# A change to a kernel

A Trainium2 kernel in raw Bass. Each change is traced through the code before it is run; then its result is given, and at the end why.

## The inputs

From the reference program:

~~~python
D_MODEL = 1024
BATCH = 1
SEQ = 512
DEPTH = 1
DEC_BATCH = 8
DEC_SEQ = 4
PAST_LEN = 4096
PAGE_SIZE = 128
HEAD_DIM = 64
MIX_WIDTH = D_MODEL
ML_WIDTH = D_MODEL // 4
ML_HEADS = ML_WIDTH // HEAD_DIM
ML_CHUNK = 64
LRU_WIDTH = D_MODEL // 4
LRU_BLOCKS = LRU_WIDTH // HEAD_DIM
LRU_C = 8.0
CONV_W = 4
NSA_WIDTH = MIX_WIDTH - ML_WIDTH - LRU_WIDTH
NSA_HEADS = NSA_WIDTH // HEAD_DIM
NSA_KV_HEADS = 2
NSA_REP = NSA_HEADS // NSA_KV_HEADS
NSA_KV_WIDTH = NSA_KV_HEADS * HEAD_DIM
CMP_BLK = 32
CMP_HID = 2 * HEAD_DIM
SLC_BLK = 64
N_SEL = 16
WINDOW = 512
WIN_QBLK = 128
SEL_QBLK = 128
FORCE_BONUS = 100.0
XA_HEADS = 4
XA_HEAD_DIM = 128
XA_INNER = XA_HEADS * XA_HEAD_DIM
N_MEM = 256
N_GROUPS = 4
EXP_PER_GROUP = 4
N_EXPERTS = N_GROUPS * EXP_PER_GROUP
EXP_FF = 256
TOP_FINE = 2
EPS = 1e-6
NEG = -1e30
IN_NAMES = ('ml_q', 'ml_k', 'ml_v', 'ml_o', 'ml_i', 'ml_f', 'lru_x', 'lru_g', 'nsa_q', 'k_cmp', 'v_cmp', 'k_slc', 'v_slc', 'k_win', 'v_win', 'nsa_gate')
~~~

The reference program's inputs, by name, type and shape:

~~~text
x_prompt: float32 [1, 512, 1024]
x_sample: float32 [8, 4, 1024]
cache_nsa_kv: float32 [1, 320, 128, 4, 2, 64]
state_nsa_win: float32 [1, 8, 512, 2, 2, 64]
state_mlstm_C: float32 [1, 8, 4, 64, 64]
state_mlstm_n: float32 [1, 8, 4, 64]
state_mlstm_m: float32 [1, 8, 4]
state_rglru_h: float32 [1, 8, 256]
state_rglru_conv: float32 [1, 8, 3, 256]
cache_mem_kv: float32 [1, 8, 256, 2, 4, 128]
page_table: int32 [8, 32]
mem_prompt: float32 [1, 256, 1024]
norm_mix: float32 [1, 1024]
w_in: float32 [1, 1024, 2848]
ml_i_bias: float32 [1, 4]
ml_f_bias: float32 [1, 4]
conv_w: float32 [1, 4, 256]
conv_b: float32 [1, 256]
lru_wa: float32 [1, 4, 64, 64]
lru_ba: float32 [1, 256]
lru_wx: float32 [1, 4, 64, 64]
lru_bx: float32 [1, 256]
lru_lambda: float32 [1, 256]
phi_w1: float32 [1, 2, 2048, 128]
phi_b1: float32 [1, 2, 128]
phi_w2: float32 [1, 2, 128, 64]
cmp_pos: float32 [1, 2, 32, 64]
mix_norm: float32 [1, 1024]
w_out: float32 [1, 1024, 1024]
norm_xa: float32 [1, 1024]
norm_mem: float32 [1, 1024]
xa_wq: float32 [1, 1024, 512]
xa_wkv: float32 [1, 1024, 1024]
xa_wo: float32 [1, 512, 1024]
norm_ffn: float32 [1, 1024]
router_gw: float32 [1, 1024, 4]
router_gb: float32 [1, 4]
router_ew: float32 [1, 1024, 16]
router_eb: float32 [1, 16]
exp_w_gate: float32 [1, 16, 1024, 256]
exp_w_up: float32 [1, 16, 1024, 256]
exp_w_down: float32 [1, 16, 256, 1024]
final_norm: float32 [1024]
~~~

## The kernel

This version passes the check below. Parts that the changes do not touch are left out, as marked.

~~~python
from contextlib import ExitStack
import numpy as np
import concourse.bass as bass
from concourse import mybir
F32 = mybir.dt.float32
I32 = mybir.dt.int32
F32R = mybir.dt.float32r
ALU = mybir.AluOpType
ACT = mybir.ActivationFunctionType
AX = mybir.AxisListType.X
P = 128
D = 1024
KT = D // P
TP = 512
NB, ST = 8, 4
TS = NB * ST
NT = TP + TS
QT = TP // P
# ... lines 19 to 27 left out
XH, XD, NM = 4, 128, 256
# ... lines 29 to 32 left out
NPR = NSL // 2
LOADS = [0, 1, 2]
# ... lines 35 to 38 left out
HALF = NT // 2
EPS = 1e-6
NEG = -1e30
RING = 4
# ... lines 43 to 46 left out
V_MIX, V_XA, V_MEM, V_FFN, V_FIN, V_Y, V_CW, V_CB, V_BA, V_BX, V_LAM, V_PB, V_END = \
# ... lines 48 to 57 left out
        NCST = _at
    CONST[_name] = (_at, _n)
    _at += _n
NCONST = _at
# ... lines 62 to 129 left out
    def __init__(self, eng, sem, base=0):
        self.eng, self.sem, self.base, self.n = eng, sem, base, 0
    def step(self, ins):
        self.n += 1
        ins.then_inc(self.sem, 1)
        self.eng.wait_ge(self.sem, self.base + self.n)
# ... lines 136 to 147 left out
def build(nc, I, O, K):
    with ExitStack() as ctx:
        sem = Semaphores(nc)
        def sb(name, shape, dt=F32):
            return ctx.enter_context(nc.sbuf_tensor(name, shape, dt))
        bank = [ctx.enter_context(nc.psum_tensor(f"bank{n}", [P, 512], F32)) for n in range(8)]
        gemm_big, gemm_small = bank[0:2], bank[2:4]
        work = bank[4:8]
        cst = sb("cst", [P, NCST])
        vecT = sb("vecT", [P, V_END])
        xT = sb("xT", [P, KT, NT])
        ring = sb("ring", [P, RING, KT, P])
        yT = sb("yT", [P, KT, NT])
        memtok = sb("memtok", [P, 2, 2 * XH * XD])
        def const(name, rows=P):
            o, n = CONST[name]
            return cst[0:rows, o:o + n]
        ident = const("ident")
        w_loaded = [sem(f"w_loaded{u}") for u in range(RING)]
        w_high, w_split = sem("w_high"), [sem(f"w_split{p}") for p in range(2)]
        w_done = [sem(f"w_done{p}") for p in range(2)]
        out_taken = [sem(f"out_taken{p}") for p in range(2)]
        stage, first, dmas = {}, RING, 0
# ... lines 171 to 174 left out
        def slot_free(sp, name, it, u):
            sp.wait_ge(w_done[u % 2], stage[name][0] // 2 + 2 * it + u // 2 - 1)
        def split(dve, x, high, low, high_sem, n):
            dve.tensor_copy(high, x).then_inc(high_sem, 1)
            dve.wait_ge(high_sem, n)
            return dve.tensor_tensor(low, x, high.bitcast(F32), ALU.subtract)
# ... lines 181 to 201 left out
        def halves(par, width=NT):
            if width <= TP:
                return [(gemm_big[par][:, 0:width], 0)]
            return [(gemm_big[par][:, 0:HALF], 0), (gemm_small[par][:, 0:HALF], HALF)]
        def product(pe, outs, w, x, start, stop):
            (w_hi, w_lo), (x_hi, x_lo) = w, x
            for m, (a, c) in enumerate(((w_lo, x_hi), (w_hi, x_lo), (w_hi, x_hi))):
                for out, at in outs:
                    mm = pe.matmul(out, a, c[:, at:at + out.shape[1]], start=start and m == 0, stop=stop and m == 2)
            return mm
        def pe_gemm(pe, name, n_tiles, kts, rhs, parts, x_before, width=NT, between=None):
            o2 = stage[name][0] // 2
            with pe.Fori(0, n_tiles // RING) as it:
                for u in range(RING):
                    par = u % 2
                    if between and u == 1:
                        between(it)
                    pe.wait_ge(w_split[par], it * 2 + (o2 + u // 2 + 1))
                    pe.wait_ge(out_taken[par], it * 2 + (o2 + u // 2))
                    for k in range(kts):
                        pe.wait_ge(x_split, x_before + k + 1)
                        mm = product(pe, halves(par, width), [x[:, par, k, :] for x in parts], rhs(k),
                                     k == 0, k == kts - 1)
                    mm.then_inc(w_done[par], 1)
        def output_here(eng, name, it, u):
            eng.wait_ge(w_done[u % 2], it * 2 + stage[name][0] // 2 + u // 2 + 1)
        def act_copy(act, dst, par, n=NT):
# ... lines 229 to 231 left out
        def dve_copy(dve, dst, par, n=NT):
# ... lines 233 to 240 left out
        std_ready, rstd_ready, norm_ready = sem("std_ready"), sem("rstd_ready"), sem("norm_ready")
        sums = work[2:4]
        spare = sb("spare", [1, 8])
        stdt = sb("stdt", [P, NT])
        def norm_act(act, k, x, out, width=NT, after=None):
            for t in range(KT):
                if after:
                    act.wait_ge(out_taken[t % 2], stage[after][0] // 2 + t // 2 + 1)
                act.activation(out[:, t, 0:width], x[:, t, 0:width], ACT.Square).then_inc(sq_ready, 1)
        def norm_root(act, k, width=NT):
            act.wait_ge(ss_ready, k + 1)
            if k:
                act.wait_ge(norm_ready, KT * k)
            w = min(width, HALF)
            if width > HALF:
                act.activation(stdt[:, HALF:NT], sums[1][:, 0:HALF], ACT.Sqrt, bias=const("eps"), scale=1.0 / D)
            act.activation(stdt[:, 0:w], sums[0][:, 0:w], ACT.Sqrt, bias=const("eps"),
                           scale=1.0 / D).then_inc(std_ready, 1)
        def norm_high(act, k, out, parts, width=NT):
            for t in range(KT):
                act.wait_ge(norm_ready, KT * k + t + 1)
                act.activation(parts[0][:, t, 0:width], out[:, t, 0:width], ACT.Copy).then_inc(x_high, 1)
        def norm_pe(pe, k, out, width=NT):
            w = min(width, HALF)
            if k:
                pe.wait_ge(std_ready, k)
            for t in range(KT):
                pe.wait_ge(sq_ready, KT * k + t + 1)
                ends = dict(start=(t == 0), stop=(t == KT - 1))
                if width > HALF:
                    pe.matmul(sums[1][:, 0:HALF], const("ones"), out[:, t, HALF:NT], **ends)
                mm = pe.matmul(sums[0][:, 0:w], const("ones"), out[:, t, 0:w], **ends)
            mm.then_inc(ss_ready, 1)
# ... lines 274 to 281 left out
        x_high, x_split, x_cuts = sem("x_high"), sem("x_split"), [0]
        def split_x(dve, x, parts, tiles_, width=NT):
# ... lines 284 to 287 left out
        def norm_split(dve, k, x, gain, out, parts, width=NT):
            before = x_cuts[0]
            dve.wait_ge(std_ready, k + 1)
            dve.reciprocal(stdt[:, 0:width], stdt[:, 0:width]).then_inc(rstd_ready, 1)
            dve.wait_ge(rstd_ready, k + 1)
            for t in range(KT + 2):
                if t < KT:
                    dve.scalar_tensor_tensor(out=out[:, t, 0:width], in0=x[:, t, 0:width],
                                             scalar=vecT[:, gain + t:gain + t + 1], in1=stdt[:, 0:width],
                                             op0=ALU.mult, op1=ALU.mult).then_inc(norm_ready, 1)
                if t >= 2:
                    dve.wait_ge(x_high, before + t - 1)
                    dve.tensor_tensor(parts[1][:, t - 2, 0:width], out[:, t - 2, 0:width],
                                      parts[0][:, t - 2, 0:width].bitcast(F32), ALU.subtract).then_inc(x_split, 1)
            x_cuts[0] += KT
# ... lines 303 to 305 left out
        def store(eng, dst, src, scattered=False):
# ... lines 307 to 334 left out
            turned, turned_out = sem("turned"), sem("turned_out")
# ... lines 336 to 488 left out
        def s4(name, shape):
            return state.enter_context(nc.sbuf_tensor(name, shape, F32))
# ... lines 491 to 551 left out
        with ExitStack() as c3:
            def t3(name, shape):
                return c3.enter_context(nc.sbuf_tensor(name, shape, F32))
# ... lines 555 to 703 left out
                    def step(x, t):
                        return x[:, :, TP:NT].rearrange("p k (b t) -> p k b t", t=ST)[:, :, :, t]
# ... lines 706 to 724 left out
        with ExitStack() as c4:
            def t4(name, shape):
                return c4.enter_context(nc.sbuf_tensor(name, shape, F32))
# ... lines 728 to 1105 left out
        with ExitStack() as c5:
            def t5(name, shape):
                return c5.enter_context(nc.sbuf_tensor(name, shape, F32))
# ... lines 1109 to 1219 left out
        with ExitStack() as c6:
            def t6(name, shape):
                return c6.enter_context(nc.sbuf_tensor(name, shape, F32))
# ... lines 1223 to 1390 left out
        with ExitStack() as c7:
            def t7(name, shape, dt=F32):
                return c7.enter_context(nc.sbuf_tensor(name, shape, dt))
            R = 32
# ... lines 1395 to 1481 left out
            with nc.Block() as block:
# ... lines 1483 to 1601 left out
                    def turn(b, h):
                        bank_ = (gemm_small[0], gemm_big[0])[h]
                        for i in range(4):
                            mm = pe.transpose(bank_[:, P * i:P * i + P], ss[:, h, P * i:P * i + P], ident)
                        mm.then_inc(pt_mm, 1)
# ... lines 1607 to 1687 left out
                def _(act):
# ... lines 1689 to 1725 left out
                    for b in range(NB):
                        more = b + 1 < NB
                        ahead = range(AHEAD) if b + 2 < NB else ()
                        for n in range(1, NKT):
# ... lines 1730 to 1732 left out
                            if n == 4:
                                act.wait_ge(m_ready, b * 2 + 1)
                                act.activation(sw[:, :], sw[:, :], ACT.Exp, bias=gm[:, 9:10], accum_out=gm[:, 7:8])
                                act.activation(sn[:, 1, :], sn[:, 1, :], ACT.Exp, bias=gm[0:R, 9:10],
                                               accum_out=st[:, 7:8]).then_inc(e_ready, 1)
# ... lines 1738 to 1752 left out
                def _(dve):
# ... lines 1754 to 1822 left out
                    def turned(b, n):
                        dve.wait_ge(pt_mm, b * 3 + n + 1)
                        dve.wait_ge(o_mm, b * NO + NO)
                        if n == 0:
                            dve.tensor_copy(PT0[:, 0:P + R], work[0][:, 0:P + R])
                            dve.tensor_copy(PT0[0:TS, P + R:P + 3 * R], work[0][0:TS, P + R:P + 3 * R])\
                                .then_inc(pt_out, 1)
                        else:
                            dve.tensor_copy(PTs[:, 0, :], gemm_small[0][:, :]).then_inc(pt_out, 1)
# ... lines 1832 to 1902 left out
        def tile_of(x, it, u):
            return x[:, bass.ds(it * RING + u, 1), :].rearrange("p a n -> p (a n)")
        NR, NQ = 4 + NE, QT + 1
        rb = ctx.enter_context(nc.sbuf_tensor("rb", [P, NR], F32))
# ... lines 1907 to 1916 stand in the diff
            ox = yT[:, 0:XH, :]
            heads = cross.enter_context(nc.sbuf_tensor("heads", [P, KT * 16 + D], F32))
            hstd = stdt[0:16, :]
            heads_here, spread_here = sem("heads_here"), sem("spread_here")
            hsq, hss, hsd, hinv, hspread, y_norm = (
                sem(f"head_{n}") for n in ("sq", "sum", "std", "inv", "spread", "norm"))
            with nc.Block() as block:
                @block.sync
                def _(sp):
                    sp.dma_start(heads[:, 0:KT * 16], K["heads"][:, 0:KT * 16]).then_inc(heads_here, 16)
                    sp.dma_start(heads[0:16, KT * 16:], K["heads"][0:16, KT * 16:]).then_inc(spread_here, 16)
                    w = I["w_out"][0]
                    for n in range(8):
# ... lines 1930 to 1933 left out
                        sp.dma_start(ring[:, u, 0:4, :], w[0:512, cols_].rearrange("(k p) n -> p k n", p=P))\
                            .then_inc(w_loaded[u], 16)
# ... lines 1936 to 1966 left out
                def _(act):
# ... lines 1968 to 1970 left out
                    for i in range(2):
                        ins = act.activation(hstd[:, HALF * i:HALF * i + HALF], work[i][0:16, 0:HALF], ACT.Sqrt,
                                             bias=const("eps", 16), scale=1.0 / HD)
# ... lines 1974 to 1981 left out
                def _(dve):
# ... lines 1983 to 1988 left out
                    for k in range(KT + 2):
                        if k < KT:
                            dve.wait_ge(hspread, k + 1)
                            for i in range(2):
                                half = slice(HALF * i, HALF * i + HALF)
# ... lines 1994 to 2019 left out
            with ExitStack() as c9:
                def t9(name, shape):
                    return c9.enter_context(nc.sbuf_tensor(name, shape, F32))
                XS = XD ** -0.5
# ... lines 2024 to 2042 left out
                xk_mm, xk_out, xs_mm, xs_max, xp_exp, xd, xt_mm, xt_out, xv_mm, xo_out, chain9 = (
# ... lines 2044 to 2048 left out
                with nc.Block() as block:
# ... lines 2050 to 2063 left out
                    def _(pe):
# ... lines 2065 to 2106 left out
                        def turn(b):
                            pe.wait_ge(kx_here[b % KX], 16 * (b // KX + 1))
                            if b:
                                pe.wait_ge(sk_out, 2 * b)
                            for i in range(2):
                                for h in (2 * i, 2 * i + 1):
                                    for c in range(2):
                                        at = NM * (h % 2) + P * c
                                        mm = pe.transpose(work[i][:, at:at + P], kx[:, b % KX, c, P * h:P * h + P], ident)
                                mm.then_inc(sk_mm, 1)
                        turn(0)
                        for b in range(NB):
# ... lines 2119 to 2121 left out
                            for h in range(XH):
                                at = TS * (XH * b + h)
# ... lines 2124 to 2133 left out
                        for i in range(2):
                            for b in range(4 * i, 4 * i + 4):
                                for c in range(2):
                                    for h in range(XH):
                                        at = P * (b - 4 * i)
# ... lines 2139 to 2148 left out
                    def _(act):
                        def weights(n):
# ... lines 2151 to 2153 left out
                            act.activation(Px[:, n % 2, :], work[n % 4][:, 0:NM], ACT.Exp, bias=sx[:, n % 4, 1:2],
                                           scale=XS, accum_out=sx[:, n % 4, 2:3]).then_inc(xp_exp, 1)
# ... lines 2156 to 2178 left out
                        act.activation(Pm[:, :], work[2][:, 0:NM], ACT.Exp, bias=sx[:, 0, 1:2], scale=XS,
                                       accum_out=sx[:, 0, 2:3]).then_inc(sp_ready, 1)
# ... lines 2181 to 2184 left out
                    def _(dve):
# ... lines 2186 to 2220 left out
                        for i in range(2):
                            dve.wait_ge(so_mm, i + 1)
                            for b in range(4 * i, 4 * i + 4):
# ... lines 2224 to 2230 stand in the diff
            gu_here, dn_here = [sem(f"gu_here{j}") for j in range(GR)], [sem(f"dn_here{j}") for j in range(WR)]
            gate_w, up_w = (I[n][0].rearrange("e (p k) f -> e p (k f)", p=P) for n in ("exp_w_gate", "exp_w_up"))
            down_w = I["exp_w_down"][0].rearrange("e (p j) n -> e p (j n)", p=P)
            def load_gate_up(sp, to, j, e, used=None):
                for m, w in enumerate((gate_w, up_w)):
                    sp.dma_start(to[:, m, :], w[bass.ds(e, 1)].rearrange("a p n -> p (a n)"), cond=used)\
                        .then_inc(gu_here[j], 16)
            def load_down(sp, j, e, used=None):
                sp.dma_start(wdn[:, j, :], down_w[bass.ds(e, 1)].rearrange("a p n -> p (a n)"), cond=used)\
                    .then_inc(dn_here[j], 16)
# ... lines 2241 to 2295 stand in the diff
            ysl = idle[:, 0:2 * D].rearrange("p (s n) -> p s n", s=2)
            sl = idle[:, 2 * D:2 * D + 2 * FF].rearrange("p (s f) -> p s f", s=2)
            hid = idle[:, 2 * D + 2 * FF:2 * D + 4 * FF].rearrange("p (s f) -> p s f", s=2)
            hT = idle[:, 2 * D + 4 * FF:2 * D + 6 * FF].rearrange("p (s j n) -> p s j n", s=2, j=2)
            fifth = x_flat[:, 0:2 * KT * FF].rearrange("p (m n) -> p m n", m=2)
# ... lines 2301 to 2307 stand in the diff
            lg = t11("lg", [P, NQ, NR])
            gain = t11("gain", [P, D])
            a4 = t11("a4", [P, 8, NQ, 4])
            a1 = t11("a1", [P, 8, NQ])
            hots = t11("hots", [P, 3, NQ, NE])
            dst = t11("dst", [P, 2, NQ, NE])
            e1 = t11("e1", [P, 4, NE])
            late = t11("late", [P, NOV, NE])
# ... lines 2316 to 2320 left out
            of_slot = t11("of_slot", [P, 2 * NQ, NSL])
            row_slot, row_lane = t11("row_slot", [P, 2 * NQ]), t11("row_lane", [P, 2 * NQ])
            slot_tok, slot_tok_i = t11("slot_tok", [P, NPR]), t11("slot_tok_i", [P, NPR], I32)
            map_ready, map_mm, tok_ready, xn_saved = (sem(f"d_{n}") for n in ("map", "map_mm", "tok", "xn_saved"))
            row = t11("row", [P, 2, NQ])
# ... lines 2326 to 2338 stand in the diff
            f_sum, f_sq, f_std, f_out, f_chain, f_stored = (
# ... lines 2340 to 2346 stand in the diff
                    slot = LOADS[s]
                    if slot < NE:
                        return slot, None
                    if not table:
                        sp.wait_ge(late_ready, 1)
                        _, table["expert"] = nc.values_load_multi_w_load_instructions(
                            late_i[0:1, 0, 0:NOV], engines=[mybir.EngineType.SP], min_val=0, max_val=NE - 1)
                        _, table["used"] = nc.values_load_multi_w_load_instructions(
                            late_i[0:1, 1, 0:NOV], engines=[mybir.EngineType.SP], min_val=0, max_val=1)
# ... lines 2356 to 2370 stand in the diff
                        sp.wait_ge(gu_mm, n)
                        for s in range(GR, NSL):
                            if (s - GR) // 2 == n - 1:
                                load_gate_up(sp, gate_up_at(s % GR), s % GR, *filled(sp, s))
                        if n >= 2:
                            sp.wait_ge(y_mm, n - 1)
                            for s in (2 * n, 2 * n + 1):
                                load_down(sp, s % WR, *filled(sp, s))
                    for q in range(NQ):
# ... lines 2380 to 2383 left out
                        sp.dma_start(to, xn_tok[0:rows, q, :]).then_inc(f_stored, 16)
# ... lines 2385 to 2387 left out
                def _(pool):
# ... lines 2389 to 2399 left out
                    pool.wait_ge(slots_ready, 1)
                    pool.wait_ge(row_ready, 1)
                    for n in range(NPR):
                        pool.wait_ge(y_act, n + 1)
                        pool.wait_ge(y_dve, n + 1)
# ... lines 2405 to 2410 left out
                    for j in range(2):
                        pool.wait_ge(y_here[j], 16 * (NPR // 2))
                    for q in range(NQ):
                        rows = rows_of[q]
                        for k in range(2):
                            pool.indirect_dma_start(
                                gbuf[0:rows, q, k, :], None, rows_dram[:, :],
# ... lines 2418 to 2439 stand in the diff
                    H = hots[:, 2, :, :]
                    def count(out, left, right, **ends):
                        return pe.matmul(out, left, right, skip_group_check=True, **ends)
                    def hot(q0, q1, rows=P):
# ... lines 2444 to 2446 left out
                    count(rank[0:TS, QT * NE:NQ * NE], before[0:TS, 0:TS], hot(QT, NQ, TS), start=False, stop=False)
                    for back in range(1, NQ):
                        count(rank[:, back * NE:NQ * NE], ones, hot(0, NQ - back), start=False, stop=False)
                    for q in range(QT):
# ... lines 2451 to 2457 stand in the diff
                        mm = pe.matmul(work[2][:, 256:256 + NSL], of_lane[0:rows, n, :], of_slot[0:rows, n, :],
                                       start=(n == 0), stop=(n == 2 * NQ - 1))
                    mm.then_inc(map_mm, 1)
# ... lines 2461 to 2468 stand in the diff
                        mm.then_inc(xt_mm, 1)
# ... lines 2470 to 2477 stand in the diff
                        for k in range(KT):
                            for j in range(2):
                                half = slice(SL * j, SL * j + SL)
                                mm = pe.matmul(gemm_big[n % 2][half, :].rearrange("p (m f) -> p m f", m=2),
                                               XT[:, n % 2, k, half], w[j][:, :, k, :],
                                               start=(k == 0), stop=(k == KT - 1))
                        mm.then_inc(gu_mm, 1)
                    def turn_hidden(n):
                        pe.wait_ge(h_ready, n + 1)
                        if n:
                            pe.wait_ge(ht_out, n)
# ... lines 2489 to 2491 left out
                        mm.then_inc(ht_mm, 1)
                    def down(n):
                        for j in range(2):
                            pe.wait_ge(dn_here[(2 * n + j) % WR], 16 * (2 * n // WR + 1))
                        pe.wait_ge(ht_out, n + 1)
                        if n:
                            pe.wait_ge(y_act, n)
                            pe.wait_ge(y_dve, n)
                        for half in range(2):
                            for i in range(2):
                                at = D * i + 512 * half
                                for j in range(2):
                                    rows = slice(SL * j, SL * j + SL)
# ... lines 2505 to 2511 stand in the diff
                        if n:
                            turn_hidden(n - 1)
                        if n + 1 < NPR:
                            turn_slot(n + 1)
                        if n:
                            down(n - 1)
                    turn_hidden(NPR - 1)
# ... lines 2519 to 2556 stand in the diff
                    for q in range(NQ):
                        rows = rows_of[q]
                        act.wait_ge(f_sum, q + 1)
                        act.activation(gbuf[0:rows, q, 0, :], x_tok[0:rows, q, :], ACT.Square,
                                       accum_out=fin[0:rows, 0, q:q + 1]).then_inc(f_sq, 1)
                        act.wait_ge(f_sq, q + 1)
                        act.activation(fin[0:rows, 1, q:q + 1], fin[0:rows, 0, q:q + 1], ACT.Sqrt,
                                       bias=const("eps", rows), scale=1.0 / D).then_inc(f_std, 1)
# ... lines 2565 to 2576 stand in the diff
                        c.step(dve.tensor_reduce(top, x, AX, ALU.max))
                        c.step(dve.tensor_tensor(hot, x, top.unsqueeze(2).to_broadcast([P, NQ, 4]), ALU.is_equal))
                        c.step(dve.tensor_tensor(hot, hot, prio, ALU.mult))
                        c.step(dve.tensor_reduce(seen, hot, AX, ALU.max))
# ... lines 2581 to 2585 left out
                    dve.tensor_tensor(g_p, g_log, g_top.unsqueeze(2).to_broadcast([P, NQ, 4]), ALU.subtract)\
                        .then_inc(r_sub, 1)
                    dve.wait_ge(r_exp, 1)
# ... lines 2589 to 2607 left out
                    rank = work[3][:, 0:NQ * NE]
# ... lines 2609 to 2657 left out
                    dve.tensor_copy(late_i[0:1, 1, :], used_[0:1, :]).then_inc(late_ready, 1)
# ... lines 2659 to 2667 left out
                    dve.tensor_copy(slot_row[:, :], slot_at[:, :]).then_inc(slots_ready, 1)
                    dve.wait_ge(r_exp, 2)
                    w1_, w2_ = g_sum, g_top
                    c.step(dve.tensor_scalar(w1_, e2, 1.0, None, ALU.add))
                    c.step(dve.reciprocal(w1_, w1_))
                    c.step(dve.tensor_tensor(w1_, w1_, g_w, ALU.mult))
# ... lines 2674 to 2681 stand in the diff
                            .then_inc(ht_out, 1)
                    def take_y(n):
                        dve.wait_ge(y_mm, n + 1)
# ... lines 2685 to 2690 stand in the diff
                            take_hidden(n - 1)
                        dve.wait_ge(sl_ready, n + 1)
                        if n >= 2:
                            dve.wait_ge(ht_mm, n - 1)
                        dve.tensor_tensor(hid[:, n % 2, :], gemm_big[n % 2][:, FF:2 * FF], sl[:, n % 2, :], ALU.mult)\
                            .then_inc(h_ready, 1)
# ... lines 2697 to 2703 left out
                    dve.wait_ge(gain_here, 16)
# ... lines 2705 to 2734 left out
def kernel(**inputs):
# ... lines 2736 to 2749 left out
    for name, shape in _OUTS:
        outs[name] = nc.dram_tensor(f"out_{name}", shape, F32, kind="ExternalOutput").ap()
# ... lines 2752 to 2754 left out
~~~

## The check

Each version is built for the chip and then run in the instruction-level simulator with its race detector on. The run must end, and the outputs must be finite and agree with the reference within bounds. A version can fail by a data race, a semaphore race, a deadlock, NaN or inf, wrong values, a read of memory that it has not written, or a refusal by the build. The simulator fills memory that was never written with NaN and refuses most reads of bytes that still belong to an earlier tile. The race detector takes semaphore waits and drains, with what follows from them, as order. Queue order serves between TensorE's matmuls and transposes, except in the row-tile case below; on another engine it does not order a compute instruction's write after an earlier compute instruction's read, whatever the distance. It also counts as data races, when nothing orders them, two engines on one PSUM bank and 32-partition quadrant, reads included; two matmuls from different row tiles of one tiling mode into one bank and quadrant; and two Pool instructions in which different Q7 cores both read or both write the same 16 partitions, the cores being counted from each operand's start partition. A wait on an engine's compute instruction covers its earlier compute instructions. Most reads of SBUF or PSUM bytes last written under another tensor's name are refused, padding included.

## Change 1, to the kernel above

~~~diff
--- before.py
+++ after.py
@@ -1907,10 +1907,6 @@
         with ExitStack() as c8:
             nparts = [c8.enter_context(nc.sbuf_tensor(n, [P, KT, NT], F32R)) for n in ("n_high", "n_low")]
             wparts = [c8.enter_context(nc.sbuf_tensor(n, [P, 2, KT, P], F32R)) for n in ("w8_high", "w8_low")]
-            rw_ = c8.enter_context(nc.sbuf_tensor("rw_", [P, KT, NR], F32))
-            rparts = [c8.enter_context(nc.sbuf_tensor(n, [P, KT, NR], F32R)) for n in ("r_high", "r_low")]
-            r_here, rw_high, rw_split, lt_mm, lt_out = (sem(n) for n in ("r_here", "rw_high", "rw_split", "lt_mm", "lt_out"))
-            lgT = stdt[0:NR, :]
             cross = c8.enter_context(ExitStack())
             nT = cross.enter_context(nc.sbuf_tensor("nT", [P, KT, NT], F32))
             qx = cross.enter_context(nc.sbuf_tensor("qx", [P, XH, NT], F32))
@@ -2224,7 +2220,21 @@
                                 dve.tensor_copy(ox[:, :, TP + ST * b:TP + ST * b + ST],
                                                 work[i][:, P * (b - 4 * i):P * (b - 4 * i) + P].rearrange(
                                                     "p (h s) -> p h s", h=XH)[:, :, ST * b:ST * b + ST])
-            cross.close()
+        x_tok, slot_cst = sb("x_tok", [P, NQ, D]), sb("slot_cst", [P, NCONST - NCST])
+        turn_gain = sb("turn_gain", [P, KT])
+        tok_st = sb("tok_st", [P, 4, NQ])
+        rows_of = [P] * QT + [TS]
+        r_here, slot_cst_here, turn_gain_here = sem("r_here"), sem("slot_cst_here"), sem("turn_gain_here")
+        rw_scaled, lt_mm, early_mm, early_out, late_mm, x_tok_out = (
+            sem(n) for n in ("rw_scaled", "lt_mm", "tok_early_mm", "tok_early_out", "tok_late_mm", "x_tok_out"))
+        st_zero, tok_sq, tok_sum, tok_std, tok_rstd = (sem(f"tok_{n}") for n in ("zero", "sq", "sum", "std", "rstd"))
+        token_logits = work[3]
+        late_bank = [work[0], work[1], work[2], gemm_big[0], gemm_small[0]]
+        with ExitStack() as c10:
+            nparts = [c10.enter_context(nc.sbuf_tensor(n, [P, XH, NT], F32R)) for n in ("o_high", "o_low")]
+            wparts = [c10.enter_context(nc.sbuf_tensor(n, [P, 2, XH, P], F32R)) for n in ("w10_high", "w10_low")]
+            rw_ = c10.enter_context(nc.sbuf_tensor("rw_", [P, KT, NR], F32))
+            spare_sq = c10.enter_context(nc.sbuf_tensor("spare_sq", [P, 512], F32))
             WR, GR = 4, 5
             wgu = ctx.enter_context(nc.sbuf_tensor("wgu", [P, 3, 2, KT * FF], F32, side="right"))
             wdn = ctx.enter_context(nc.sbuf_tensor("wdn", [P, WR, 2 * D], F32, side="right"))
@@ -2241,55 +2251,118 @@
             with nc.Block() as block:
                 @block.sync
                 def _(sp):
-                    w = I["xa_wo"][0].rearrange("(k p) n -> p k n", p=P)
-                    for n in range(8):
-                        slot_free(sp, "xo", n // RING, n % RING)
-                        sp.dma_start(ring[:, n % RING, 0:XH, :], w[:, :, P * n:P * n + P]).then_inc(w_loaded[n % RING], 16)
                     sp.dma_start(rw_[:, :, 0:4], I["router_gw"][0].rearrange("(k p) n -> p k n", p=P))\
                         .then_inc(r_here, 16)
                     sp.dma_start(rw_[:, :, 4:NR], I["router_ew"][0].rearrange("(k p) n -> p k n", p=P))\
                         .then_inc(r_here, 16)
                     sp.dma_start(rb[:, 0:4], I["router_gb"].to_broadcast([P, 4])).then_inc(r_here, 16)
                     sp.dma_start(rb[:, 4:NR], I["router_eb"].to_broadcast([P, NE])).then_inc(r_here, 16)
+                    sp.dma_start(slot_cst[:, :], K["const"][:, NCST:NCONST]).then_inc(slot_cst_here, 16)
+                    sp.dma_start(turn_gain[:, :], I["norm_ffn"][0].rearrange("(p k) -> p k", k=KT))\
+                        .then_inc(turn_gain_here, 16)
+                    w = I["xa_wo"][0].rearrange("(k p) n -> p k n", p=P)
+                    for n in range(8):
+                        slot_free(sp, "xo", n // RING, n % RING)
+                        sp.dma_start(ring[:, n % RING, 0:XH, :], w[:, :, P * n:P * n + P]).then_inc(w_loaded[n % RING], 16)
                     for j in range(3):
                         load_gate_up(sp, wgu[:, j, :, :], j, LOADS[j])
                         load_down(sp, j, LOADS[j])
                 @block.tensor
                 def _(pe):
-                    pe_gemm(pe, "xo", 8, XH, lambda k: [x[:, k, :] for x in nparts], wparts, 4 * KT)
-                    norm_pe(pe, 3, yT)
-                    pe.wait_ge(rw_split, 1)
-                    pe.wait_ge(std_ready, 4)
-                    for k in range(KT):
-                        pe.wait_ge(x_split, 4 * KT + XH + k + 1)
-                        mm = product(pe, [(work[i][0:NR, 0:HALF], HALF * i) for i in range(2)],
-                                     [x[:, k, :] for x in rparts], [x[:, k, :] for x in nparts], k == 0, k == KT - 1)
-                    mm.then_inc(lt_mm, 1)
+                    o2 = stage["xo"][0] // 2
+                    def turn(q, bank_, tiles_, at):
+                        rows = rows_of[q]
+                        for k in tiles_:
+                            mm = pe.transpose(bank_[0:rows, P * (k - at):P * (k - at) + P],
+                                              xT[:, k, P * q:P * q + rows], ident)
+                        return mm
+                    def turn_early(q):
+                        if q >= 3:
+                            pe.wait_ge(early_out, q - 2)
+                        turn(q, work[q % 3], range(4), 0).then_inc(early_mm, 1)
+                    def logits(k):
+                        for q in range(NQ):
+                            rows = rows_of[q]
+                            mm = pe.matmul(token_logits[0:rows, NR * q:NR * q + NR], xT[:, k, P * q:P * q + rows],
+                                           rw_[:, k, :], start=(k == 0 and q == 0), stop=(k == KT - 1 and q == NQ - 1),
+                                           skip_group_check=True)
+                        return mm
+                    between = {4: (0, 1), 5: (2, 3), 6: (4,)}
+                    for n in range(8):
+                        par = n % 2
+                        pe.wait_ge(w_split[par], o2 + n // 2 + 1)
+                        pe.wait_ge(out_taken[par], o2 + n // 2)
+                        for k in range(XH):
+                            pe.wait_ge(x_split, 4 * KT + k + 1)
+                            mm = product(pe, halves(par), [x[:, par, k, :] for x in wparts], [x[:, k, :] for x in nparts],
+                                         k == 0, k == XH - 1)
+                        mm.then_inc(w_done[par], 1)
+                        if n:
+                            if n == 1:
+                                pe.wait_ge(rw_scaled, 1)
+                            pe.wait_ge(out_taken[(n - 1) % 2], o2 + (n - 1) // 2 + 1)
+                            logits(n - 1)
+                        for q in between.get(n, ()):
+                            turn_early(q)
+                    pe.wait_ge(early_out, NQ)
+                    for q in range(NQ):
+                        turn(q, late_bank[q], range(4, 7), 4)
+                    pe.wait_ge(out_taken[1], o2 + 4)
+                    for q in range(NQ):
+                        turn(q, late_bank[q], range(7, 8), 4).then_inc(late_mm, 1)
+                    logits(KT - 1).then_inc(lt_mm, 1)
                 @block.scalar
                 def _(act):
-                    norm_act(act, 3, xT, yT, after="xo")
-                    norm_root(act, 3)
-                    norm_high(act, 3, yT, nparts)
+                    act.wait_ge(st_zero, 1)
+                    act.activation(tok_st[0:1, 3, 0:1], tok_st[0:1, 3, 0:1], ACT.Sqrt)
+                    unused = yT[:, XH:KT, :].rearrange("p k n -> p (k n)")
+                    squares = [unused[:, 512 * q:512 * q + 512] for q in range(QT)] + [spare_sq]
+                    for q in range(NQ):
+                        rows = rows_of[q]
+                        act.wait_ge(early_mm, q + 1)
+                        act.activation(x_tok[0:rows, q, 0:512], work[q % 3][0:rows, :], ACT.Copy)
+                        act.activation(squares[q][0:rows, :], work[q % 3][0:rows, :], ACT.Square,
+                                       accum_out=tok_st[0:rows, 0, q:q + 1]).then_inc(early_out, 1)
+                    act.wait_ge(early_out, NQ)
+                    for q in range(NQ):
+                        rows = rows_of[q]
+                        act.wait_ge(late_mm, q + 1)
+                        act.activation(squares[q][0:rows, :], late_bank[q][0:rows, :], ACT.Square,
+                                       accum_out=tok_st[0:rows, 1, q:q + 1]).then_inc(tok_sq, 1)
+                    act.wait_ge(tok_sum, 1)
+                    act.activation(tok_st[:, 2, :], tok_st[:, 0, :], ACT.Sqrt, bias=const("eps"), scale=1.0 / D)\
+                        .then_inc(tok_std, 1)
                 @block.vector
                 def _(dve):
                     def split_xo(it, u):
                         split_weights(dve, "xo", it, u, wparts, XH)
+                    dve.memset(tok_st[:, :, :], 1.0).then_inc(st_zero, 1)
                     split_x(dve, ox, nparts, range(XH))
                     split_first(split_xo)
+                    dve.wait_ge(r_here, 64)
+                    dve.tensor_tensor(rw_[:, :, :], rw_[:, :, :],
+                                      vecT[:, V_FFN:V_FFN + KT].unsqueeze(2).to_broadcast([P, KT, NR]), ALU.mult)\
+                        .then_inc(rw_scaled, 1)
                     def take_xo(it, n):
                         output_here(dve, "xo", it, n)
                         dve_add(dve, tile_of(xT, it, n), n % 2).then_inc(out_taken[n % 2], 1)
                     split_and_take(dve, 2, split_xo, take_xo)
-                    dve.wait_ge(r_here, 64)
-                    split(dve, rw_[:, :, :], rparts[0][:, :, :], rparts[1][:, :, :], rw_high, 1).then_inc(rw_split, 1)
-                    norm_split(dve, 3, xT, V_FFN, yT, nparts)
-                    dve.wait_ge(lt_mm, 1)
-                    dve.tensor_copy(lgT[:, 0:HALF], work[0][0:NR, 0:HALF])
-                    dve.tensor_copy(lgT[:, HALF:NT], work[1][0:NR, 0:HALF]).then_inc(lt_out, 1)
+                    def take_late(q):
+                        rows = rows_of[q]
+                        dve.wait_ge(tok_sq, q + 1)
+                        dve.tensor_copy(x_tok[0:rows, q, 512:D], late_bank[q][0:rows, :]).then_inc(x_tok_out, 1)
+                    for q in range(3):
+                        take_late(q)
+                    dve.wait_ge(tok_sq, NQ)
+                    dve.tensor_tensor(tok_st[:, 0, :], tok_st[:, 0, :], tok_st[:, 1, :], ALU.add).then_inc(tok_sum, 1)
+                    take_late(3)
+                    dve.wait_ge(tok_std, 1)
+                    dve.reciprocal(tok_st[:, 3, :], tok_st[:, 2, :]).then_inc(tok_rstd, 1)
+                    take_late(4)
         with ExitStack() as c11:
             def t11(name, shape, dt=F32):
                 return c11.enter_context(nc.sbuf_tensor(name, shape, dt))
-            xn_tok, x_tok = t11("xn_tok", [P, NQ, D]), t11("x_tok", [P, NQ, D])
+            xn_tok = t11("xn_tok", [P, NQ, D])
             xs = ring[:, :, :, :].rearrange("p u k n -> p u (k n)")
             XT = memtok[:, :, :].rearrange("p s (k n) -> p s k n", k=KT)
             idle = yT[:, :, :].rearrange("p k n -> p (k n)")
@@ -2301,7 +2374,6 @@
             fourth = xn_tok[:, :, :].rearrange("p q n -> p (q n)")[:, 0:2 * KT * FF].rearrange("p (m n) -> p m n", m=2)
             def gate_up_at(j):
                 return fifth if j == WR else fourth if j == WR - 1 else wgu[:, j, :, :]
-            slot_cst = t11("slot_cst", [P, NCONST - NCST])
             def slot_const(name, rows=P):
                 o, n = CONST[name]
                 return slot_cst[0:rows, o - NCST:o - NCST + n]
@@ -2326,13 +2398,13 @@
             row_i = t11("row_i", [P, 2, NQ], I32)
             late_i = t11("late_i", [1, 2, NOV], I32)
             fin = t11("fin", [P, 3, NQ])
-            l_mm, chain11, r_exp, r_sub = (sem(f"r_{n}") for n in ("l_mm", "chain", "exp", "sub"))
-            tk_mm, tk_out, hot_ready, rank_mm, row_ready, late_ready, slots_ready = (
-                sem(f"d_{n}") for n in ("tk_mm", "tk_out", "hot", "rank", "row", "late", "slots"))
-            gain_here, slot_cst_here = sem("gain_here"), sem("slot_cst_here")
+            chain11, r_exp, r_sub = (sem(f"r_{n}") for n in ("chain", "exp", "sub"))
+            xn_ready, hot_ready, rank_mm, row_ready, late_ready, slots_ready = (
+                sem(f"d_{n}") for n in ("xn", "hot", "rank", "row", "late", "slots"))
+            gain_here = sem("gain_here")
             xs_here = [sem(f"xs_here{j}") for j in range(RING)]
-            xt_mm, xt_act, xt_dve, gu_mm, sl_ready, h_ready, ht_mm, ht_out, y_mm, y_act, y_dve = (
-                sem(f"e_{n}") for n in ("xt_mm", "xt_act", "xt_dve", "gu_mm", "sl", "h", "ht_mm", "ht_out", "y_mm",
+            xt_mm, xt_out, gu_mm, sl_ready, h_ready, ht_mm, ht_out, y_mm, y_act, y_dve = (
+                sem(f"e_{n}") for n in ("xt_mm", "xt_out", "gu_mm", "sl", "h", "ht_mm", "ht_out", "y_mm",
                                         "y_act", "y_dve"))
             y_here = [sem(f"y_here{j}") for j in range(2)]
             g_here = [sem(f"g_here{q}") for q in range(NQ)]
@@ -2340,7 +2412,6 @@
                 sem(f"f_{n}") for n in ("sum", "sq", "std", "out", "chain", "stored"))
             gbuf = wgu[:, :, :, :].rearrange("p j m n -> p (j m n)")[:, 0:2 * NQ * D].rearrange(
                 "p (q k n) -> p q k n", q=NQ, k=2)
-            rows_of = [P] * QT + [TS]
             with nc.Block() as block:
                 table = {}
                 def filled(sp, s):
@@ -2356,15 +2427,13 @@
                     return table["expert"][slot - NE], table["used"][slot - NE]
                 @block.sync
                 def _(sp):
-                    sp.dma_start(slot_cst[:, :], K["const"][:, NCST:NCONST]).then_inc(slot_cst_here, 16)
+                    load_gate_up(sp, gate_up_at(WR), WR, LOADS[WR])
                     for q in range(NQ):
-                        sp.wait_ge(tk_out, 2 * q + 2)
+                        sp.wait_ge(xn_ready, q + 1)
                         sp.dma_start(xn_dram[P * q:P * q + rows_of[q], :], xn_tok[0:rows_of[q], q, :]).then_inc(xn_saved, 16)
                     sp.wait_ge(xn_saved, 16 * NQ)
                     load_gate_up(sp, gate_up_at(WR - 1), WR - 1, *filled(sp, WR - 1))
                     load_down(sp, WR - 1, *filled(sp, WR - 1))
-                    sp.wait_ge(tk_out, 4 * NQ)
-                    load_gate_up(sp, gate_up_at(WR), WR, *filled(sp, WR))
                     sp.dma_start(gain[:, :], I["final_norm"].rearrange("(a n) -> a n", a=1).to_broadcast([P, D]))\
                         .then_inc(gain_here, 16)
                     for n in range(1, NPR):
@@ -2418,22 +2487,6 @@
                                 bass.IndirectOffsetOnAxis(ap=row_i[0:rows, k, q:q + 1], axis=0)).then_inc(g_here[q], 16)
                 @block.tensor
                 def _(pe):
-                    for q in range(NQ):
-                        n = rows_of[q]
-                        mm = pe.transpose(work[2][0:n, NR * q:NR * q + NR], lgT[:, P * q:P * q + n], ident[0:NR, 0:NR])
-                    mm.then_inc(l_mm, 1)
-                    def turn_tokens(src, n):
-                        for q in range(NQ):
-                            rows, at = rows_of[q], P * q
-                            for half in range(2):
-                                if n >= 2:
-                                    pe.wait_ge(tk_out, n - 1)
-                                for i in range(4):
-                                    mm = pe.transpose(work[n % 2][0:rows, P * i:P * i + P],
-                                                      src[:, 4 * half + i, at:at + rows], ident)
-                                mm.then_inc(tk_mm, 1)
-                                n += 1
-                    turn_tokens(yT, 0)
                     pe.wait_ge(hot_ready, 1)
                     pe.wait_ge(slot_cst_here, 16)
                     rank = work[3]
@@ -2451,7 +2504,6 @@
                         count(rank[:, NQ * NE:NQ * NE + NE], ones, hot(q, q + 1), start=False, stop=False)
                     count(rank[:, NQ * NE:NQ * NE + NE], ones[0:TS, :], hot(QT, NQ, TS), start=False, stop=True)\
                         .then_inc(rank_mm, 1)
-                    turn_tokens(xT, 2 * NQ)
                     pe.wait_ge(map_ready, 1)
                     for n in range(2 * NQ):
                         rows = rows_of[n % NQ]
@@ -2461,8 +2513,7 @@
                     def turn_slot(n):
                         pe.wait_ge(xs_here[n % RING], 16 * (n // RING + 1))
                         if n:
-                            pe.wait_ge(xt_act, n)
-                            pe.wait_ge(xt_dve, n)
+                            pe.wait_ge(xt_out, 2 * n)
                         view = xs[:, n % RING, :].rearrange("p (d k) -> p k d", k=KT)
                         for k in range(KT):
                             mm = pe.transpose(work[k // 4][:, P * (k % 4):P * (k % 4) + P], view[:, k, :], ident)
@@ -2470,8 +2521,7 @@
                     def gate_up(n):
                         for j in range(2):
                             pe.wait_ge(gu_here[(2 * n + j) % GR], 32 * ((2 * n + j) // GR + 1))
-                        pe.wait_ge(xt_act, n + 1)
-                        pe.wait_ge(xt_dve, n + 1)
+                        pe.wait_ge(xt_out, 2 * n + 2)
                         if n >= 2:
                             pe.wait_ge(h_ready, n - 1)
                         w = [gate_up_at((2 * n + j) % GR).rearrange("p m (k f) -> p m k f", k=KT) for j in range(2)]
@@ -2505,7 +2555,6 @@
                                     mm = pe.matmul(gemm_small[half][rows, :], hT[:, n % 2, i, rows],
                                                    wdn[:, (2 * n + j) % WR, at:at + 512], start=(i == 0), stop=(i == 1))
                         mm.then_inc(y_mm, 1)
-                    pe.wait_ge(tk_out, 4 * NQ)
                     turn_slot(0)
                     for n in range(NPR):
                         gate_up(n)
@@ -2519,38 +2568,26 @@
                     down(NPR - 1)
                 @block.scalar
                 def _(act):
-                    n = 0
-                    exps = 0
-                    for tok_ in (xn_tok, x_tok):
-                        for q in range(NQ):
-                            for half in range(2):
-                                act.wait_ge(tk_mm, n + 1)
-                                act.activation(tok_[0:rows_of[q], q, 512 * half:512 * half + 512],
-                                               work[n % 2][0:rows_of[q], :], ACT.Copy).then_inc(tk_out, 1)
-                                n += 1
-                                if n == 2:
-                                    act.wait_ge(r_sub, 1)
-                                    act.activation(a4[:, 1, :, :], a4[:, 1, :, :], ACT.Exp).then_inc(r_exp, 1)
-                                if n == 2 * NQ:
-                                    act.wait_ge(r_sub, 2)
-                                    act.activation(a1[:, 4, :], a1[:, 4, :], ACT.Exp).then_inc(r_exp, 1)
-                    def turned(n):
-                        act.wait_ge(xt_mm, n + 1)
-                        act.activation(XT[:, n % 2, 0:4, :], work[0][:, :].rearrange("p (k t) -> p k t", k=4), ACT.Copy)\
-                            .then_inc(xt_act, 1)
+                    act.wait_ge(r_sub, 1)
+                    act.activation(a4[:, 1, :, :], a4[:, 1, :, :], ACT.Exp).then_inc(r_exp, 1)
+                    act.wait_ge(x_tok_out, NQ)
+                    act.wait_ge(tok_rstd, 1)
+                    for q in range(NQ):
+                        rows = rows_of[q]
+                        act.activation(xn_tok[0:rows, q, :], x_tok[0:rows, q, :], ACT.Copy,
+                                       scale=tok_st[0:rows, 3, q:q + 1]).then_inc(xn_ready, 1)
+                    act.wait_ge(r_sub, 2)
+                    act.activation(a1[:, 4, :], a1[:, 4, :], ACT.Exp).then_inc(r_exp, 1)
                     def take_y(n):
                         act.wait_ge(y_mm, n + 1)
                         if n >= 2:
                             act.wait_ge(y_here[n % 2], 16 * (n // 2))
                         act.activation(ysl[:, n % 2, 0:512], gemm_small[0][:, :], ACT.Copy).then_inc(y_act, 1)
-                    turned(0)
                     for n in range(NPR):
                         act.wait_ge(gu_mm, n + 1)
                         if n >= 2:
                             act.wait_ge(h_ready, n - 1)
                         act.activation(sl[:, n % 2, :], gemm_big[n % 2][:, 0:FF], ACT.Silu).then_inc(sl_ready, 1)
-                        if n + 1 < NPR:
-                            turned(n + 1)
                         if n:
                             take_y(n - 1)
                     take_y(NPR - 1)
@@ -2565,12 +2602,16 @@
                 @block.vector
                 def _(dve):
                     c = Chain(dve, chain11)
-                    c.step(dve.memset(lg[:, :, :], 0.0))
-                    dve.wait_ge(l_mm, 1)
-                    bias = rb[:, :].unsqueeze(1)
-                    dve.tensor_tensor(lg[:, 0:QT, :], work[2][:, 0:NR * QT].rearrange("p (q n) -> p q n", n=NR),
-                                      bias.to_broadcast([P, QT, NR]), ALU.add)
-                    c.step(dve.tensor_tensor(lg[0:TS, QT, :], work[2][0:TS, NR * QT:NR * NQ], rb[0:TS, :], ALU.add))
+                    c.step(dve.memset(lg[:, QT:NQ, :], 0.0))
+                    dve.wait_ge(lt_mm, 1)
+                    dve.wait_ge(tok_rstd, 1)
+                    rstd = tok_st[:, 3, :].unsqueeze(2)
+                    dve.tensor_tensor(lg[:, 0:QT, :], token_logits[:, 0:NR * QT].rearrange("p (q n) -> p q n", n=NR),
+                                      rstd[:, 0:QT, :].to_broadcast([P, QT, NR]), ALU.mult)
+                    c.step(dve.tensor_tensor(lg[0:TS, QT, :], token_logits[0:TS, NR * QT:NR * NQ],
+                                             tok_st[0:TS, 3, QT:NQ].to_broadcast([TS, NR]), ALU.mult))
+                    c.step(dve.tensor_tensor(lg[:, :, :], lg[:, :, :], rb[:, :].unsqueeze(1).to_broadcast([P, NQ, NR]),
+                                             ALU.add))
                     prio = slot_const("prio").rearrange("p (q j) -> p q j", j=4)
                     dve.wait_ge(slot_cst_here, 16)
                     def first_max(x, hot, top, seen):
@@ -2674,8 +2715,11 @@
                     c.step(dve.tensor_tensor(w2_, w1_, e2, ALU.mult))
                     def turned(n):
                         dve.wait_ge(xt_mm, n + 1)
-                        dve.tensor_copy(XT[:, n % 2, 4:8, :], work[1][:, :].rearrange("p (k t) -> p k t", k=4))\
-                            .then_inc(xt_dve, 1)
+                        for i in range(2):
+                            dve.tensor_tensor(XT[:, n % 2, 4 * i:4 * i + 4, :],
+                                              work[i][:, :].rearrange("p (k t) -> p k t", k=4),
+                                              turn_gain[:, 4 * i:4 * i + 4].unsqueeze(2).to_broadcast([P, 4, P]),
+                                              ALU.mult).then_inc(xt_out, 1)
                     def take_hidden(n):
                         dve.wait_ge(ht_mm, n + 1)
                         dve.tensor_copy(hT[:, n % 2, :, :], work[2][:, 0:FF].rearrange("p (j t) -> p j t", j=2))\
@@ -2685,6 +2729,7 @@
                         if n >= 2:
                             dve.wait_ge(y_here[n % 2], 16 * (n // 2))
                         dve.tensor_copy(ysl[:, n % 2, 512:D], gemm_small[1][:, :]).then_inc(y_dve, 1)
+                    dve.wait_ge(turn_gain_here, 16)
                     turned(0)
                     for n in range(NPR):
                         if n:
~~~

### Trace

1. Hunks in order.
- c8 head: drops `rw_`, `rparts`, `lgT` and five semaphores.
- After block 9: `cross.close()` goes, c8 ends; `x_tok`, `slot_cst`, `turn_gain`, `tok_st` on `ctx`; c10 holds new `nparts`, `wparts`, `rw_`, `spare_sq`; `token_logits = work[3]`; `late_bank`.
- xo block: router loads first; hand-written gemm with `logits` and transposes of `xT`; ScalarE copies and squares; VectorE scales `rw_`, forms rstd.
- c11: allocations and semaphores renamed; `xt_act`/`xt_dve` become `xt_out`.
- Sync: `load_gate_up(..., WR, LOADS[WR])` moves to the top; `xn_ready` replaces `tk_out`.
- TensorE: logit and token transposes removed.
- ScalarE: writes `xn_tok` from `x_tok`.
- VectorE: logits times rstd plus bias; `turned` multiplies by `turn_gain`.

2. Allocation. `x_tok` is 5×1024×4 = 20480 B, moved from c11. `nT` and `qx` were already freed here, and the new `nparts` are 2×4×544×4 = 17408 B against 34816 B. The four `sb` calls come after c8 closes and before c10 opens, so they nest. `ox` is a view of `yT`, which survives. Peak space falls in the xo block.

3. `LOADS[WR]`. The printed line is `LOADS = [0, 1, 2]` and `WR` is 4. Is index 4 in range? The passing `filled` does `slot = LOADS[s]` and is called with `WR - 1`, `WR` and every `s` in `range(GR, NSL)`, so the list has more than four entries by build time. The lines that extend it (35 to 38) are left out. `filled` handled slot 4 in both forms; the new call passes `LOADS[4]` as an expert index, valid only below `NE`; its value is not printed. The DMA writes `fifth`, a view of `x_flat`, at the top of the new block; the definition of `x_flat` is left out. Every reader of `xT` now sits in the previous block, and the removed `turn_tokens(xT, ...)` was the reason for the removed `tk_out >= 4 * NQ` wait.

4. Gemm waits. For n = 0..7, `w_split[par] >= o2 + n//2 + 1` and `out_taken[par] >= o2 + n//2` equal `pe_gemm`'s with `it*2 + u//2 = n//2`. `x_split >= 4*KT + k + 1` is the old `x_before`. `logits(n-1)` waits `out_taken[(n-1)%2] >= o2 + (n-1)//2 + 1`: n=1 gives tile 0 added, n=4 gives tile 3, n=7 gives tile 6. The final `out_taken[1] >= o2 + 4` is tile 7. Early turns read tiles 0..3 after n=4; late turns read 4..6 after n=7, then 7. Each read of `xT` follows its add.

5. Deadlock? `rw_scaled` comes after `split_first` and `r_here >= 64`, four DMAs at the head of the Sync queue with no wait. Tile n's take needs only `w_done` of gemm n, which is issued before TensorE waits on tile n-1; later weight splits need loads gated by `slot_free` on gemms already issued. The internals of `split_and_take` are left out, and its call is unchanged. No cycle shows.

6. `logits` accumulation. Five groups share `work[3]` in columns 20q..20q+20 if NE is 16. Only k=0, q=0 has `start`, over 128 partitions. The Trainium skill, PSUM — Partial Sum Buffer, states that this clears the bits of the whole bank on the written quadrants, and later groups on disjoint columns overwrite first, then add. Transposes in between go to other banks: `work[0..2]`, `gemm_big[0]`, `gemm_small[0]`. Contraction is 128 rows everywhere, so one row tile. q=4 writes rows 0:32 only and only 0:32 are read.

7. Early banks. q=0,1,2 use `work[0..2]`; q=3 reuses `work[0]` after `early_out >= 1`, q=4 `work[1]` after `early_out >= 2`. The increment sits on the Square, which covers the earlier Copy. Only ScalarE reads them. Before the late turns, `early_out >= 5` frees all three.

8. Late banks. `gemm_big[0]` and `gemm_small[0]` held gemm 6's output, read by `dve_add`; the wait at n=7, `out_taken[0] >= o2 + 4`, precedes the late transposes. Columns are 0:384 for k=4..6 and 384:512 for k=7. Could ScalarE read bank q while TensorE writes it? `late_mm >= q+1` follows that bank's last write; the five banks are distinct. VectorE's `take_late(q)` waits `tok_sq >= q+1`, so its read follows ScalarE's on that bank. VectorE's add of tile 7 uses the parity-1 banks, outside the list.

9. `squares`. `yT[:, 4:8, :]` flattens to 2176 columns; four slices end at 2048, disjoint from `ox` (tiles 0..3). Second writes follow `act.wait_ge(early_out, NQ)`, ordering write after write on ScalarE.

10. `tok_st`. The memset of 1.0 precedes ScalarE through `st_zero`. Does `accum_out` add onto the 1.0? The Trainium skill does not say directly; ScalarE: Activation LUTs describes only an accumulator output, and the destination is an output operand as in `fin[0:rows, 0, q:q + 1]`. An extra 2 on a sum near 1024 would shift rstd by about 0.1%. Rows 32..127 of q=4 hold 1+1, finite. The add waits `tok_sq >= 5`, covering the early sums. Sqrt waits `tok_sum`, the reciprocal waits `tok_std`, which covers the dummy Sqrt on `tok_st[0:1, 3, 0:1]`. The memset against VectorE's later writes is ordered through `st_zero` and `tok_sq`.

11. In-place `rw_` scaling. Load is `(k p) n`, and `vecT[:, V_FFN + t]` scaled tile t per partition in `norm_split`, the same layout. Logits = rstd·Σ x·g·w + b, as before. Both SBUF inputs start at partition 0; both matmul operands are F32.

12. c11 VectorE head. The memset of `lg[:, 4:5]` is chained before the q=4 write; the step on the second multiply covers the first; the add reads fully written `lg`. Each instruction has one PSUM input. TensorE's `rank` write to `work[3]` waits `hot_ready`, raised by VectorE after those reads. `rank` only touches its own columns; its opening `start` line is left out.

13. `xn_tok` lacks the gain; `turned` supplies it. `view` is `p (d k) -> p k d`, so after transposing, partition d of tile k is feature 8d+k; `turn_gain` loads `(p k)`, the same feature, matching weights `(p k) f`. `x_tok` columns 128k+p are natural order.

14. `xt_out`. Two increments per trip: `turn_slot(n)` needs 2n, `gate_up(n)` needs 2n+2, one producer engine. VectorE's write of `XT[n%2]` follows `xt_mm >= n+1`, covering `gate_up(n-2)`. The removed `tk_out` wait guarded `work[0..1]` against ScalarE reads that now end in the earlier block. ScalarE's order Exp, five copies, Exp waits only on `r_sub` and finished counts; `fourth` loads after `xn_saved >= 80`.

15. No printed line yields a certain fault. The riskiest new access is the late transpose into `gemm_big[0]` and `gemm_small[0]`, closed by `pe.wait_ge(out_taken[(n - 1) % 2], o2 + (n - 1) // 2 + 1)` at n=7, with `tok_sq` separating the two readers. Open points are the unprinted `LOADS[4]` and `x_flat`. The forecast is a pass.

Verdict before the run: it passes the check (chance of passing: 66 in 100).

### Result

The version passed the check. It also gave the right result on a Trainium2 chip.

## Why change 1 passed

A near version failed with a data race:

~~~text
PsumBankConflict: PSUM bank conflict (core 0): Activation READ(bank4) and the earlier DVE READ(bank4) both use PSUM bank 4, partitions 0-31, and nothing orders them: the earlier instruction is DVE instruction #1422 and engine Activation is only synchronized with DVE instructions through #1421.
Prior Instruction I-12129 : DVE TensorCopy wait:S[tok_late_mm]>=1 out=[dt.float32@x_tok_set+512:[[5120, 128], [1, 512]]] in=[dt.float32@bank4_set:[[512, 128], [1, 512]]]  update:S[x_tok_out]++1
[cut]
~~~

From that version to this one:

~~~diff
--- before.py
+++ after.py
@@ -2348,12 +2348,16 @@
                         dve_add(dve, tile_of(xT, it, n), n % 2).then_inc(out_taken[n % 2], 1)
                     split_and_take(dve, 2, split_xo, take_xo)
-                    for q in range(NQ):
+                    def take_late(q):
                         rows = rows_of[q]
-                        dve.wait_ge(late_mm, q + 1)
+                        dve.wait_ge(tok_sq, q + 1)
                         dve.tensor_copy(x_tok[0:rows, q, 512:D], late_bank[q][0:rows, :]).then_inc(x_tok_out, 1)
+                    for q in range(3):
+                        take_late(q)
                     dve.wait_ge(tok_sq, NQ)
                     dve.tensor_tensor(tok_st[:, 0, :], tok_st[:, 0, :], tok_st[:, 1, :], ALU.add).then_inc(tok_sum, 1)
+                    take_late(3)
                     dve.wait_ge(tok_std, 1)
                     dve.reciprocal(tok_st[:, 3, :], tok_st[:, 2, :]).then_inc(tok_rstd, 1)
+                    take_late(4)
         with ExitStack() as c11:
             def t11(name, shape, dt=F32):
~~~

The fragile place is `late_bank`. Each of its five PSUM banks is read by two engines: ScalarE's `ACT.Square` into `squares[q]` and VectorE's `tensor_copy` into `x_tok[0:rows, q, 512:D]`. The rule stands in the check and in the Trainium skill, PSUM — Partial Sum Buffer: two engines on one bank and 32-partition quadrant collide even when both only read, and the chip then raises an error and colliding readers mostly get wrong data. The message agrees.

In the near version both readers waited only on `late_mm >= q + 1`, which orders each after TensorE but not against the other. The message names the VectorE side: I-12129, a TensorCopy waiting on `tok_late_mm >= 1`, reading `bank4`. That is q = 0, since `work = bank[4:8]` and `late_bank[0]` is `work[0]`. The line of the Activation instruction is cut from the message. It is the Square of `late_bank[0]`: ScalarE's other reads of `work[0]` in this block end before `early_out >= NQ`, which TensorE awaits before the late transposes.

The passing version has `dve.wait_ge(tok_sq, q + 1)` in `take_late`. The Square on bank q raises `tok_sq` after its own wait on `late_mm`, so the copy follows both the transposes and ScalarE's read. Later Squares run on other banks. Placing `take_late(3)` and `take_late(4)` later only reorders VectorE's work. No chip run of the near version is shown.

The trace in hindsight. The forecast was right. Step 8 decided it: "`take_late(q)` waits `tok_sq >= q+1`", the line that the near version lacked. Step 15 ranked the late transposes as the riskiest access and gave this wait second place; the near run shows the two readers to be the risk that bit.

Step 12's "Each instruction has one PSUM input" is loose: the two multiplies have one, the bias add has none, so the limit of one is kept. Step 2's falling peak depends on the width of `slot_cst`, which is not printed. Steps 3 (`LOADS[4]`, `x_flat`), 5 (`split_and_take`) and 12 (the opening `start` of `rank`) rested on left-out lines. Step 6 assumed NE = 16, and step 10 inferred the behaviour of `accum_out`. The pass and the chip run show for the tested inputs that the index is valid, no deadlock arises, and the outputs are within bounds. The `tok_st` sums alone would not show whether `accum_out` adds onto the 1.0, since the bounds are not printed and step 10 puts that shift at about 0.1%.

To carry over. When a change has ScalarE and VectorE both read the same PSUM bank and quadrant, check that semaphore waits or drains, with what follows from them, order one reader after the other, as VectorE's wait on ScalarE's `tok_sq` does here. A shared wait on the matmul orders neither against the other.
